# A change to a kernel

A Trainium2 kernel in raw Bass for eight cores. Each change is traced through the code before it is run; then its result is given, and at the end why.

## The inputs

From the reference program:

~~~python
D_MODEL = 2048
BATCH = 1
SEQ = 512
DEPTH = 1
GRID_W = 64
CTX_LEN = 256
EPS = 1e-6
NEG_INF = -1e30
NA_HEADS = 16
NA_HEAD_DIM = 64
NA_WIDTH = NA_HEADS * NA_HEAD_DIM
NA_WIN_H = 8
NA_WIN_W = 16
NA_QBLOCK_W = 16
NA_BAND_W = NA_QBLOCK_W + NA_WIN_W
NA_SCALE = NA_HEAD_DIM ** -0.5
MLA_HEADS = 8
MLA_NOPE_DIM = 128
MLA_ROPE_DIM = 64
MLA_V_DIM = 128
MLA_WIDTH = MLA_HEADS * MLA_V_DIM
MLA_Q_RANK = 768
MLA_KV_RANK = 512
MLA_Q_BLOCK = 128
MLA_SCALE = (MLA_NOPE_DIM + MLA_ROPE_DIM) ** -0.5
ROPE_THETA = 10000.0
PEER_HEADS = 8
PEER_N_KEYS = 128
PEER_N_EXPERTS = PEER_N_KEYS * PEER_N_KEYS
PEER_KEY_DIM = 256
PEER_TOPK = 16
PEER_TOKEN_BLOCK = 128
IN_SPLITS = (NA_WIDTH, NA_WIDTH, NA_WIDTH, MLA_Q_RANK, MLA_KV_RANK, MLA_ROPE_DIM, D_MODEL, D_MODEL)
IN_COLS = sum(IN_SPLITS)
kernel_name = 'hybrid_natten_mla_peer_dit_block'
_drawn_inputs = setup_inputs
def setup_inputs(seed: int = 0) -> dict:
    key = jax.random.key(seed)
    ks = jax.random.split(key, 24)
    f32 = jnp.float32
    L = DEPTH
    def nrm(k, shape, scale):
        return jax.random.normal(k, shape, f32) * scale
    def gain(k, shape):
        return 1.0 + 0.1 * jax.random.normal(k, shape, f32)
    return {
        'x': nrm(ks[0], (BATCH, SEQ, D_MODEL), 1.0),
        'c': nrm(ks[1], (BATCH, D_MODEL), 1.0),
        'ctx': nrm(ks[2], (BATCH, CTX_LEN, D_MODEL), 1.0),
        'c_ctx': nrm(ks[3], (D_MODEL,), 1.0),
        'w_ada': nrm(ks[4], (L, D_MODEL, 6 * D_MODEL), 0.5 * D_MODEL ** -0.5),
        'b_ada': nrm(ks[5], (L, 6 * D_MODEL), 0.01),
        'g_pre_mix': gain(ks[6], (L, D_MODEL)),
        'g_post_mix': gain(ks[7], (L, D_MODEL)),
        'g_pre_ffn': gain(ks[8], (L, D_MODEL)),
        'g_post_ffn': gain(ks[9], (L, D_MODEL)),
        'w_in': nrm(ks[10], (L, D_MODEL, IN_COLS), D_MODEL ** -0.5),
        'na_rpb': nrm(ks[11], (L, NA_HEADS, 2 * NA_WIN_H - 1, 2 * NA_WIN_W - 1), 0.1),
        'mla_g_q': gain(ks[12], (L, MLA_Q_RANK)),
        'mla_w_q_b': nrm(ks[13], (L, MLA_Q_RANK, MLA_HEADS * (MLA_NOPE_DIM + MLA_ROPE_DIM)), MLA_Q_RANK ** -0.5),
        'mla_g_kv': gain(ks[14], (L, MLA_KV_RANK)),
        'mla_w_kv_b': nrm(ks[15], (L, MLA_KV_RANK, MLA_HEADS * (MLA_NOPE_DIM + MLA_V_DIM)), MLA_KV_RANK ** -0.5),
        'w_branch_a': nrm(ks[16], (L, NA_WIDTH, D_MODEL), NA_WIDTH ** -0.5),
        'w_branch_b': nrm(ks[17], (L, MLA_WIDTH, D_MODEL), MLA_WIDTH ** -0.5),
        'w_out': nrm(ks[18], (L, D_MODEL, D_MODEL), D_MODEL ** -0.5),
        'peer_w_query': nrm(ks[19], (L, D_MODEL, PEER_HEADS * PEER_KEY_DIM), D_MODEL ** -0.5),
        'peer_subkeys': nrm(ks[20], (L, PEER_HEADS, 2, PEER_N_KEYS, PEER_KEY_DIM // 2), (PEER_KEY_DIM // 2) ** -0.5),
        'peer_u': nrm(ks[21], (L, PEER_N_EXPERTS, D_MODEL), D_MODEL ** -0.5),
        'peer_v': nrm(ks[22], (L, PEER_N_EXPERTS, D_MODEL), (PEER_HEADS * PEER_TOPK) ** -0.5),
    }
def setup_inputs(seed=0):
    import zlib
    import numpy as np
    out = dict(_drawn_inputs(seed))
    spreads = {}
    factors = {}
    for name, (base, spread) in spreads.items():
        noise = np.random.default_rng([zlib.crc32(name.encode()), seed]).standard_normal(out[name].shape)
        drawn = base * np.exp(spread * noise) if base else spread * noise
        out[name] = jnp.asarray(drawn.astype(out[name].dtype))
    for name, factor in factors.items():
        out[name] = (out[name] * factor).astype(out[name].dtype)
    return out
~~~

## The kernel

This version passes the check below. Parts that the changes do not touch are left out, as marked.

~~~python
import numpy as np
import concourse.bass as bass
from concourse import mybir
F32 = mybir.dt.float32
F32R = mybir.dt.float32r
U32 = mybir.dt.uint32
ALU = mybir.AluOpType
ACT = mybir.ActivationFunctionType
AX = mybir.AxisListType
NCORES = 8
P = 128
D = 2048
KD = D // P
OWN = 64
ROWS, GRID_W = 8, 64
COLS = GRID_W // NCORES
BAND = 24 * ROWS
CTX = 256
NKV = BAND + CTX
# ... lines 20 to 25 left out
RANK = 512
NRC = RANK // P
QRANK = 768
PAIRS = 8
# ... lines 30 to 40 stand in the diff
MOD_UNITS = tuple(KD // r for r in MOD_ROWS)
FILL = [("ada2", u) for u in range(ADA2)] + [("gt2_dve", u) for u in range(GT2_DVE)]
SIZE = {"mod0": 2048, "mod1": 2048, "mod2": 2048, "mod3": 1536, "ckv": 1024, "kpe": 1024, "ka": 2048, "va": 2048, "qa": 2048, "cq": 1536, "gate": 2048,
        "qb": 1536, "wkn": 2048, "wv": 1024, "wa": 2048, "wb": 2048, "wo": 2048, "wq": 2048, "gt2": 2048,
        "ada2": 2048, "gt2_dve": 2048}
def unit_order():
    units, fill = [], iter(FILL)
    def take(name, *ids):
        units.extend((name, i) for i in ids)
    def filler(n):
        units.extend(next(fill) for _ in range(n))
# ... lines 52 to 70 left out
    for i in range(3):
        take("qa", 2 * i, 2 * i + 1)
        take("ka", 5 + i)
        filler(2)
    take("qa", 6, 7)
    for i in range(4):
        take("va", i)
# ... lines 78 to 101 stand in the diff
    take("wa", *range(4, 8))
    take("wb", *range(4, 8))
    take("wo", *range(16))
    take("wq", *range(16))
    take("gt2", *range(GT2_UNITS))
    return units
NA_GATES = dict(zip((0, 2, 3, 4, 5, 6, 7, 8), range(8, 24, 2)))
ML_UNITS = [("gate", 24), ("gate", 26), ("gate", 28), ("gate", 30), ("wa", 0), ("wa", 2)]
UNITS = unit_order()
AT = {u: n for n, u in enumerate(UNITS)}
PE_UNITS = [u for u in UNITS if u not in FILL]
# ... lines 113 to 121 stand in the diff
        pe_free.append(max([PE_AT[u] + 1 for u in under if u in PE_AT], default=0))
        fill_free.append(max([FILL.index(u) + 1 for u in under if u not in PE_AT], default=0))
        places.append(at)
# ... lines 125 to 130 stand in the diff
FILL_CQ = 20
N_VEC = 58
VEC_B, VEC_PRE, VEC_GQ, VEC_GKV = 0, 32, 48, 54
U_SLOTS = V_SLOTS = 7
# ... lines 135 to 141 left out
def build(nc, a):
    m = {}
    def region(at, *spec):
        for name, shape, dt in spec:
            n = (4 * int(np.prod(shape[1:])) + 31) // 32 * 32
            m[name] = nc.alloc_sbuf_tensor_at(name, shape, dt, offset=at)
            at += n
        assert at <= nc.sbuf_usable_end, (spec[0][0], at, nc.sbuf_usable_end)
        return at
    fixed = region(16512,
                   ("ident", [P, P], F32), ("ones", [P, P], F32), ("halves", [P, P], F32),
                   ("iota", [P, 16], F32), ("vecs", [P, N_VEC], F32), ("cvec", [P, 2 * KD], F32), ("csig", [P, 2 * KD], F32),
                   ("csilu", [P, 2 * KD + 32], F32), ("c1", [P, KD], F32), ("mod1", [P, 32, 2], F32), ("scale1", [P, KD, 2], F32),
                   ("eps", [P, 1], F32), ("ckv_ss", [P, 8], F32), ("ckv_root", [P, 8], F32), ("ckv_rs", [P, 8], F32),
                   ("ss", [P, 8], F32), ("root", [P, 8], F32), ("rs", [P, 8], F32),
                   ("nmax", [P, 16], F32), ("nraw", [P, 4], F32), ("rsum", [P, 16], F32), ("rinv", [P, 16], F32),
# ... lines 158 to 165 stand in the diff
    region(rest_at, ("x_rest", [P, KD, TC - NKV], F32))
    assert kv_at + 16896 >= region(kv_at, ("sq", [P, 2, TC], F32), ("xsum", [P, TC], F32), ("xroot", [P, TC], F32), ("xrs", [P, TC], F32),
           ("mrow", [P, 384], F32))
    assert kv_at + 4 * PAIRS * NKV + 14336 >= region(
        kv_at + 16896, ("kpe", [P, NKV], F32), ("kpe_s", [P, NKV], F32), ("key_cos", [P, NKV], F32), ("key_sin", [P, NKV], F32))
    region(rest_at + 4096, ("qn", [P, 512], F32))
    region(rest_at, ("qz", [P, PAIRS, 2, OWN], F32), ("qa_sb", [P, 512], F32), ("cqn", [P, 384], F32), ("cqT", [P, 6, OWN], F32),
           ("qnT", [P, MPAIRS, P], F32), ("qpe", [P, MPAIRS, 64], F32),
# ... lines 174 to 185 stand in the diff
    pq_at = kv_at + 6 * 4096
    region(ckv_at, ("subk", [P, 16, P], F32), ("q_sb", [P, 2, 512], F32), ("qT", [P, 8, P], F32), ("sc", [P, 8, P], F32),
           ("cand", [P, 2, 256], F32), ("cand2", [P, 4, P], F32))
    region(x_at,
# ... lines 190 to 207 left out
    M = type("M", (), m)
    ps = nc.alloc_psum_tensor("ps", [P, 8, 512], F32)
    psf = ps[:, :, :].rearrange("p b n -> p (b n)")
    sem = nc.alloc_semaphore
    w_ld = [sem(f"w_loaded{i}") for i in range(W_SEMS)]
    unit_done = sem("unit_done")
# ... lines 214 to 221 stand in the diff
         "eps_ready", "c_sigmoid_ready", "c_silu_ready", "x_squares", "x_squares_added", "x_square_sums", "x_root_ready",
         "x_rs_ready", "x_normed", "mod_rows_ready", "mod_columns", "mod1_ready", "scale1_ready", "h_even_ready",
         "h_odd_ready", "h_own_ready"))
# ... lines 225 to 233 stand in the diff
     ml_rinv, ml_p, ml_t, ml_pT, ml_pv, ml_olat, ob_ok) = (sem(n) for n in (
         "na_bias_masked", "na_scores", "na_biased", "na_max_ready", "na_exp_ready", "na_rinv_ready", "na_probs",
# ... lines 236 to 249 stand in the diff
    half = lambda h: slice(OWN * h, OWN * h + OWN)
    def parts(k):
        return (M.x_kv[:, k, 0:BAND], 0), (M.x_kv[:, k, BAND:NKV], 1), (M.x_rest[:, k, :], 0)
    with nc.Block() as block:
        @block.sync
        def _(sp):
            sp.dma_start(M.cvec[:, :], a["cvec"]).then_inc(c_ld, 16)
            for g in range(MOD_GROUPS):
                ks = slice(4 * g, 4 * g + 4)
# ... lines 259 to 275 stand in the diff
            sp.dma_start(a["out"], M.out[:, :, :]).then_inc(out_st, 16)
            sp.wait_ge(out_st, 16)
        @block.gpsimd
        def _(pool):
            pool.memset(M.acc[:, :, :], 0.0).then_inc(acc_zero, 1)
            pool.wait_ge(acc_zero, 1)
            pool.memset(M.kpe[:, :], 0.0).then_inc(kpe_zero, 1)
            pool.dma_start(M.acc[0:1, 0:3, :].rearrange("p s n -> p (s n)"), a["b_ada2"]).then_inc(acc_ld, 16)
# ... lines 284 to 288 left out
            for t in range(OWN + 2):
                if t == N_EARLY:
                    pool.wait_ge(unit_done, done("gt2", GT2_UNITS - 1))
# ... lines 292 to 295 left out
                if t >= 2:
                    if t - 2 >= V_SLOTS:
                        pool.wait_ge(pv_ok, t - 2 - V_SLOTS + 1)
                    gather(t - 2, v_slot, v_ld, "peer_v")
        @block.scalar
        def _(act):
            for name in ("ones", "ident", "vecs", "halves", "iota", "own_rope", "swap"):
                act.dma_start(m[name][:], a[name]).then_inc(const_ld, 16)
            for name in ("key_cos", "key_sin"):
                act.dma_start(m[name][:, :], a[name]).then_inc(kt_ld, 16)
            act.wait_ge(c_ld, 16)
            act.activation(M.csig[:, :], M.cvec[:, :], ACT.Sigmoid).then_inc(csig_ok, 1)
            for k in range(KD):
# ... lines 309 to 313 left out
                act.activation(M.sq[:, k % 2, NKV:TC], M.x_rest[:, k, :], ACT.Square).then_inc(sq_ok, 1)
            act.wait_ge(ss_ok, 1)
            act.wait_ge(eps_ok, 1)
            act.activation(M.xroot[:, :], psf[:, 1024:1024 + TC], ACT.Sqrt, bias=M.eps[:, 0:1], scale=1.0 / D).then_inc(xroot_ok, 1)
            for g in range(MOD_GROUPS):
                k0, k1 = MOD_CHUNKS[g]
                act.wait_ge(unit_done, done(f"mod{g}", MOD_UNITS[g] - 1))
                if g:
                    act.wait_ge(cols_ok, g)
                act.activation(M.mrow[:, 0:64 * (k1 - k0)], ps[:, 7, 0:64 * (k1 - k0)], ACT.Copy).then_inc(rows_ok, 1)
# ... lines 324 to 330 left out
            act.wait_ge(unit_done, done("ckv", 7))
            for c in range(NCH):
                act.activation(M.ckv_tok[:, c, :], ps[:, c, :], ACT.Square, accum_out=M.ckv_ss[:, c:c + 1]).then_inc(ckv_sq, 1)
# ... lines 334 to 337 left out
            for c in range(NCH):
                act.activation(M.ckv_tok[:, c, :], ps[:, c, :], ACT.Copy, scale=M.ckv_rs[:, c:c + 1]).then_inc(ckv_ok, 1)
            def k_copy(b):
                act.wait_ge(unit_done, done("ka", b))
                act.activation(M.kT[:, b, :], ps[:, K_BANKS[b % 2], 0:NKV], ACT.Copy).then_inc(k_ok, 1)
# ... lines 343 to 347 left out
            act.wait_ge(unit_done, done("kpe", 0))
            act.dma_start(M.bias[:, :, :], a["bias"]).then_inc(na_ld, 16)
            act.dma_start(M.mask[:, :], a["mask"]).then_inc(na_ld, 16)
# ... lines 351 to 359 left out
            def v_copy(g):
                act.wait_ge(unit_done, done("va", 4 * g + 3))
                act.activation(M.val[:, :, 512 * g:512 * g + 512], ps[:, 1:4, :], ACT.Copy)
                act.activation(M.val_end[:, g, :], ps[:, 4, 0:256], ACT.Copy).then_inc(v_ok, 1)
            act.wait_ge(unit_done, done("qa", 7))
            act.activation(M.qa_sb[:, :], ps[:, 5, :], ACT.Copy).then_inc(qa_ok, 1)
            act.wait_ge(qa_t, 1)
            act.wait_ge(qz_zero, 1)
            for p in range(2):
                z = half(p)
                last = act.activation(M.qz[z, :, p, :].rearrange("p (h c) t -> p h c t", h=2),
                                      ps[z, 0, :].rearrange("p (c h t) -> p h c t", h=2, t=OWN), ACT.Copy, scale=NA_SCALE)
# ... lines 372 to 378 stand in the diff
            act.activation(M.cqn[:, :], ps[:, 6, 0:384], ACT.Copy, scale=M.rs[:, 0:1]).then_inc(cqn_ok, 1)
            act.wait_ge(cq_t, 1)
            for c in range(6):
                last = act.activation(M.cqT[:, c, :], ps[:, 0, P * (c % 3) + OWN * (c // 3):P * (c % 3) + OWN * (c // 3) + OWN], ACT.Copy,
                                      scale=M.vecs[:, VEC_GQ + c:VEC_GQ + c + 1])
            last.then_inc(cqT_ok, 1)
            act.wait_ge(unit_done, done("qb", 5))
            act.activation(M.qn[:, :], ps[:, 5, :], ACT.Copy).then_inc(qb_ok, 1)
            v_copy(1)
            def gate_copy(b):
                act.wait_ge(unit_done, done("gate", 8 * b + 7))
                act.activation(M.sg[:, b // 2, b % 2, :], ps[:, GATE_BANKS[b], :], ACT.Copy).then_inc(gate_ok, 1)
            act.wait_ge(q_t, 1)
# ... lines 392 to 397 stand in the diff
                act.activation(M.na_p[:, s % 2, :], ps[:, 6 * (s % 2), 0:NKV], ACT.Exp, bias=M.nmax[:, s:s + 1],
                               accum_out=M.rsum[:, s:s + 1]).then_inc(na_exp, 1)
            def na_pT_(s):
                act.wait_ge(na_t, s + 1)
                b = 3 + 2 * (s % 2)
                act.activation(M.na_pT[:, s % 2, 0:3, :], ps[:, b, 0:384].rearrange("p (c n) -> p c n", n=P), ACT.Copy)
                act.activation(M.na_pT[half(s % 4 // 2), s % 2, 3, :], ps[half(s % 4 // 2), b, 384:512], ACT.Copy).then_inc(na_pT, 1)
# ... lines 405 to 415 left out
            for c in range(MPAIRS):
                if c % 2:
                    act.wait_ge(unit_done, done("wkn", c // 2))
# ... lines 419 to 422 left out
            for s in range(MPAIRS + 3):
                if s == 4:
                    gate_copy(3)
                if s < MPAIRS:
# ... lines 427 to 429 left out
                    act.activation(M.ml_p[:, s % 2, :], psf[:, 1024 * (s % 2) + 64:1024 * (s % 2) + 64 + TC], ACT.Exp,
                                   bias=M.nmax[:, 8 + s:9 + s], scale=MLA_SCALE, accum_out=M.rsum[:, 8 + s:9 + s]).then_inc(ml_exp, 1)
# ... lines 432 to 437 left out
            for j in range(2):
                act.wait_ge(y_t, j + 1)
                for h in range(2):
                    last = act.activation(M.yT[:, 8 * j + 4 * h:8 * j + 4 * h + 4, :],
# ... lines 442 to 452 stand in the diff
                act.wait_ge(h2_t, j + 1)
                for h in range(2):
                    last = act.activation(M.h2T[:, 8 * j + 4 * h:8 * j + 4 * h + 4, :],
                                          ps[:, 4 + j, :].rearrange("p (c h t) -> p h c t", h=2, t=OWN)[:, h], ACT.Copy)
                last.then_inc(h2T_ok, 1)
            act.activation(M.h2_hi[:, :, :], M.h2[:, :, :], ACT.Copy).then_inc(h2_hi_ok, 1)
            act.activation(M.ident_r[:, :], M.ident[:, :], ACT.Copy).then_inc(ident_r_ok, 1)
            for j in range(2):
                act.wait_ge(unit_done, done("wq", 8 * j + 7))
                act.activation(M.q_sb[:, j, :], ps[:, 6 + j, :], ACT.Copy).then_inc(q_ok, 1)
# ... lines 463 to 466 left out
                act.activation(M.sc[:, 4 * j:4 * j + 4, :], ps[:, j, :].rearrange("p (c n) -> p c n", n=P), ACT.Copy
                               ).then_inc(sc_ok, 1)
            act.wait_ge(te_ok, 2)
            act.activation(M.tex[:, :, :], M.te[:, :, :], ACT.Exp).then_inc(tex_ok, 1)
            for b in range(OWN // BATCH):
                act.wait_ge(dsum_ok, b + 1)
# ... lines 473 to 479 stand in the diff
        def _(dve):
            dve.memset(M.eps[:, :], EPS).then_inc(eps_ok, 1)
            dve.memset(M.csilu[:, 2 * KD:], 0.0).then_inc(csilu_ok, 1)
# ... lines 483 to 487 left out
            for k in range(KD):
                dve.wait_ge(sq_ok, k + 1)
                dve.wait_ge(sq_sum, k + 1)
                dve.tensor_tensor(M.xsum[:, :], M.xsum[:, :], M.sq[:, k % 2, :], ALU.add).then_inc(sq_sum, 1)
# ... lines 492 to 495 left out
            def fill(n):
                for u in range(taken[0], taken[0] + n):
                    at, (k, section) = AT[FILL[u]], (u % KD, u // KD)
                    dve.wait_ge(w_ld[at % W_SEMS], 16 * (at // W_SEMS + 1))
                    if u:
                        dve.wait_ge(fill_used, u)
                    dve.scalar_tensor_tensor(M.acc[:, section, :], M.w[:, PLACE[at]:PLACE[at] + D], M.c1[:, k:k + 1],
                                             M.acc[:, section, :], ALU.mult, ALU.add).then_inc(fill_used, 1)
                taken[0] += n
            def x_normed(k0, k1):
                for k in range(k0, k1):
                    dve.tensor_tensor(M.x_kv[:, k, :], M.x_kv[:, k, :], M.xrs[:, 0:NKV], ALU.mult)
                    dve.tensor_tensor(M.x_rest[:, k, :], M.x_rest[:, k, :], M.xrs[:, NKV:TC], ALU.mult).then_inc(xn_ok, 1)
            dve.wait_ge(const_ld, 16 * 7)
            dve.wait_ge(csilu_ok, 3)
            dve.wait_ge(acc_ld, 16)
            x_normed(0, 2)
            for g in range(MOD_GROUPS):
# ... lines 514 to 518 left out
                for t in range(2):
                    dve.tensor_tensor(M.mod1[:, KD * t + k0:KD * t + k1, :].rearrange("p (j n) c -> p j n c", j=2),
                                      ps[:, 6, 0:64 * (k1 - k0)].rearrange("p (n t j r) -> p t j n r", t=2, j=2, r=32)[:, t, :, :, 0:2],
                                      M.vecs[:, VEC_B + KD * t + k0:VEC_B + KD * t + k1].rearrange("p (j n) -> p j n", j=2)
                                      .unsqueeze(3).to_broadcast([P, 2, (k1 - k0) // 2, 2]), ALU.add).then_inc(mod1_ok, 1)
                dve.wait_ge(mod1_ok, 2 * g + 2)
                dve.scalar_tensor_tensor(M.scale1[:, k0:k1, :], M.mod1[:, KD + k0:KD + k1, :], 1.0,
                                         M.vecs[:, VEC_PRE + k0:VEC_PRE + k1].unsqueeze(2).to_broadcast([P, k1 - k0, 2]),
                                         ALU.add, ALU.mult).then_inc(scale1_ok, 1)
# ... lines 528 to 535 left out
            dve.tensor_copy(M.h_own[:, :, :], M.x_kv[:, :, 0:OWN]).then_inc(h_own_ok, 1)
# ... lines 537 to 540 left out
            def rope(out, src, tmp, cos, sin, mul, mul_n, ok):
                x1, x2 = src[:, :, 0:32], src[:, :, 32:64]
# ... lines 543 to 548 left out
                dve.tensor_tensor(out[:, :, 32:64], out[:, :, 32:64], tmp[1], ALU.add).then_inc(ok, 1)
            dve.wait_ge(unit_done, done("kpe", 0))
            dve.wait_ge(kpe_zero, 1)
            dve.tensor_copy(M.kpe[half(0), :], ps[half(0), 6, 0:NKV])
            dve.tensor_copy(M.kpe[half(1), 0:TC - NKV], ps[half(1), 6, 0:TC - NKV]).then_inc(kpe_ok, 1)
            dve.memset(M.qz[:, :, :, :], 0.0).then_inc(qz_zero, 1)
            fill(FILL_KPT)
            dve.wait_ge(kpe_ok, 1)
            dve.wait_ge(kt_ld, 32)
            dve.tensor_tensor(M.kpT[:, :], M.kpe[:, :], M.key_cos[:, :], ALU.mult)
            dve.wait_ge(kp_t, 1)
            dve.tensor_tensor(M.kpe_s[:, :], ps[:, 6, 0:NKV], M.key_sin[:, :], ALU.mult).then_inc(kp_mul, 1)
            dve.wait_ge(kp_mul, 1)
            dve.tensor_tensor(M.kpT[:, :], M.kpT[:, :], M.kpe_s[:, :], ALU.add).then_inc(kpT_ok, 1)
            dve.wait_ge(na_ld, 32)
            dve.tensor_tensor(M.bias[:, :, :], M.bias[:, :, :], M.mask[:, :].unsqueeze(1).to_broadcast([P, PAIRS, BAND]),
                              ALU.add).then_inc(bm_ok, 1)
            fill(FILL_CQ)
            dve.wait_ge(root_ok, 1)
            dve.reciprocal(M.rs[:, 0:1], M.root[:, 0:1]).then_inc(rs_ok, 1)
            fill(ADA2 + GT2_EARLY - taken[0])
            dve.wait_ge(unit_done, done("qb", 5))
# ... lines 571 to 577 stand in the diff
                dve.wait_ge(rinv, n)
                dve.tensor_scalar(p, p, M.rinv[:, col:col + 1], None, ALU.mult).then_inc(probs, 1)
            dve.wait_ge(bm_ok, 1)
            for s in range(PAIRS + 2):
                if s < PAIRS:
                    b = 6 * (s % 2)
                    dve.wait_ge(na_s, s + 1)
                    dve.tensor_tensor(ps[:, b, 0:BAND], ps[:, b, 0:BAND], M.bias[:, s, :], ALU.add).then_inc(na_add, 1)
                    dve.wait_ge(na_add, s + 1)
                    dve.tensor_reduce(M.nmax[:, s:s + 1], ps[:, b, 0:NKV], AX.X, ALU.max, negate=True).then_inc(na_max, 1)
                    softmax_norm(M.na_p[:, s % 2, :], na_exp, s + 1, s, na_rinv, na_p)
                if s >= 2:
                    dve.wait_ge(na_pv, s - 1)
# ... lines 591 to 593 left out
            for s in range(MPAIRS + 3):
# ... lines 595 to 601 left out
                if 2 <= s < MPAIRS + 2:
                    dve.wait_ge(ml_pv, s - 1)
                    dve.tensor_tensor(M.olat[:, s % 2, :, :], ps[:, 7, :].rearrange("p (r n) -> p r n", n=P),
                                      M.vecs[:, VEC_GKV:VEC_GKV + NRC].unsqueeze(2).to_broadcast([P, NRC, P]), ALU.mult
                                      ).then_inc(ml_olat, 1)
                if s >= 3:
# ... lines 608 to 616 stand in the diff
            dve.tensor_copy(M.shift2[:, :, :], ps[:, 5:7, :]).then_inc(conv_ok, 1)
            dve.wait_ge(sig_ok, 1)
            for j in range(2):
                dve.wait_ge(unit_done, done("wb", 4 * j + 3))
                for i in range(2):
                    dve.tensor_tensor(M.sg[:, i, j, :], M.sg[:, i, j, :], ps[:, BRANCH_BANKS[j][i], :], ALU.mult).then_inc(y_part, 1)
                dve.wait_ge(y_part, 2 * j + 2)
                dve.tensor_tensor(M.y[:, j, :], M.sg[:, 0, j, :], M.sg[:, 1, j, :], ALU.add).then_inc(y_ok, 1)
# ... lines 625 to 628 left out
            dve.wait_ge(root_ok, 2)
            dve.reciprocal(M.rs[:, 1:2], M.root[:, 1:2]).then_inc(rs_ok, 1)
            dve.wait_ge(rs_ok, 2)
            dve.wait_ge(conv_ok, 3)
            dve.scalar_tensor_tensor(M.zn[:, :, :], ps[:, 2:4, :], M.rs[:, 1:2], M.g1[:, :, :], ALU.mult, ALU.mult).then_inc(zn_ok, 1)
            dve.wait_ge(zn_ok, 1)
            dve.tensor_tensor(M.x1[:, :, :], M.xo[:, :, :], M.zn[:, :, :], ALU.add).then_inc(x1_ok, 1)
            dve.wait_ge(root_ok, 3)
            dve.reciprocal(M.rs[:, 2:3], M.root[:, 2:3]).then_inc(rs_ok, 1)
            dve.wait_ge(rs_ok, 3)
            dve.scalar_tensor_tensor(M.h2[:, :, :], M.x1[:, :, :], M.rs[:, 2:3], M.scale2[:, :, :], ALU.mult, ALU.mult).then_inc(h2n_ok, 1)
            dve.wait_ge(h2n_ok, 1)
            dve.tensor_tensor(M.h2[:, :, :], M.h2[:, :, :], M.shift2[:, :, :], ALU.add).then_inc(h2_ok, 1)
            dve.wait_ge(h2_hi_ok, 1)
            dve.tensor_tensor(M.h2_lo[:, :, :], M.h2[:, :, :], M.h2_hi[:, :, :].bitcast(F32), ALU.subtract).then_inc(h2_lo_ok, 1)
# ... lines 644 to 710 left out
            def weigh(b):
                ts = slice(BATCH * b, BATCH * b + BATCH)
                dve.wait_ge(gelu_ok, b + 1)
                diagonal = M.wz[:, :, :].rearrange("p t s -> p (t s)")[:, BATCH * b * (OWN + 1):(BATCH * (b + 1) - 1) * (OWN + 1) + 1:OWN + 1]
                dve.tensor_tensor(diagonal, M.eact[:, ts], M.gateT[:, ts], ALU.mult).then_inc(wz_ok, 1)
            dve.wait_ge(gateT_ok, 1)
            dve.wait_ge(wz_zero, 1)
            for t in range(OWN):
                dve.wait_ge(u_ld[t % U_SLOTS], 16 * (t // U_SLOTS + 1))
                for j in range(2):
# ... lines 721 to 724 left out
                    dve.scalar_tensor_tensor(rows, rows, 1.0, psf[:, 512 * b:512 * b + 1024], ALU.mult, ALU.mult,
                                             accum_out=M.dots[:, t, j:j + 1]).then_inc(dot_ok, 1)
                if t % BATCH == BATCH - 1:
                    dve.wait_ge(dot_ok, 2 * t + 2)
                    ts = slice(t - BATCH + 1, t + 1)
                    dve.tensor_tensor(M.dsum[:, ts], M.dots[:, ts, 0], M.dots[:, ts, 1], ALU.add).then_inc(dsum_ok, 1)
                if t % BATCH == 0 and t:
# ... lines 732 to 737 stand in the diff
                    last.then_inc(gt2_rows_ok, 1)
                if t in (GT2_AT + 4, GT2_AT + 8):
                    j = (t - GT2_AT) // 4 - 1
                    dve.wait_ge(gt2_mm, j + 1)
                    dve.tensor_tensor(M.gate2[:, j, :], ps[:, 2 + j, :], M.gate2[:, j, :], ALU.mult).then_inc(gate2_ok, 1)
            weigh(OWN // BATCH - 1)
            dve.wait_ge(root_ok, 4)
            dve.reciprocal(M.rs[:, 3:4], M.root[:, 3:4]).then_inc(rs_ok, 1)
            dve.wait_ge(rs_ok, 4)
            dve.wait_ge(gate2_ok, 2)
            dve.scalar_tensor_tensor(M.zn[:, :, :], ps[:, 0:2, :], M.rs[:, 3:4], M.gate2[:, :, :], ALU.mult, ALU.mult).then_inc(f_n, 1)
            dve.wait_ge(f_n, 1)
            dve.tensor_tensor(M.out[:, :, :], M.x1[:, :, :], M.zn[:, :, :], ALU.add).then_inc(out_ok, 1)
        @block.tensor
        def _(pe):
            def w_ready(name, i):
                n = AT[name, i]
                pe.wait_ge(w_ld[n % W_SEMS], 16 * (n // W_SEMS + 1))
                return M.w[:, PLACE[n]:PLACE[n] + SIZE[name]]
            def rows(bank, name, i, xT, k0, first, last, width=512):
# ... lines 758 to 763 left out
                t.then_inc(unit_done, 1)
            def mod_unit(g, i):
# ... lines 766 to 774 left out
                t.then_inc(unit_done, 1)
# ... lines 776 to 788 left out
            def ckv_unit(u):
# ... lines 790 to 796 left out
                t.then_inc(unit_done, 1)
            def kpe_unit():
# ... lines 799 to 802 left out
                t.then_inc(unit_done, 1)
            pe.wait_ge(sq_sum, KD + 1)
            pe.wait_ge(const_ld, 16 * 7)
            pe.matmul(ps[:, 2, :], M.ones[:, :], M.xsum[:, 0:512], start=True, stop=True)
            pe.matmul(ps[:, 3, 0:TC - 512], M.ones[:, :], M.xsum[:, 512:TC], start=True, stop=True).then_inc(ss_ok, 1)
# ... lines 808 to 837 left out
            def k_block(b):
# ... lines 839 to 846 left out
                t.then_inc(unit_done, 1)
            def ckvT(r):
                if r >= 2:
                    pe.wait_ge(ckvT_ok, r - 1)
                for c in range(NCH):
                    at = 512 * (1 + 2 * (r % 2)) + P * c
# ... lines 853 to 862 left out
            pe.matmul(ps[:, 6, 0:NKV], M.swap[:, :], M.kpe[:, :], start=True, stop=True).then_inc(kp_t, 1)
# ... lines 864 to 870 left out
            def square_sum(col, bank):
                pe.matmul(ps[:, bank, 0:1], M.halves[:, :], M.ss[:, col:col + 1], start=True, stop=True).then_inc(ssum_mm, 1)
            def v_unit(n):
# ... lines 874 to 883 left out
                t.then_inc(unit_done, 1)
            def qb_unit(i):
# ... lines 886 to 891 left out
                t.then_inc(unit_done, 1)
# ... lines 893 to 907 left out
            pe.wait_ge(qa_ok, 1)
            pe.wait_ge(k_ok, PAIRS)
            for c in range(4):
                t = pe.transpose(ps[:, 0, P * c:P * c + P], M.qa_sb[:, P * c:P * c + P], M.ident[:, :])
            t.then_inc(qa_t, 1)
            for i in range(2, 4):
                v_unit(i)
# ... lines 915 to 921 stand in the diff
            v_unit(5)
            pe.wait_ge(cqn_ok, 1)
            pe.wait_ge(qz_ok, 1)
            for c in range(3):
                t = pe.transpose(ps[:, 0, P * c:P * c + P], M.cqn[:, P * c:P * c + P], M.ident[:, :])
            t.then_inc(cq_t, 1)
            pe.wait_ge(root_ok, 1)
            pe.wait_ge(cqT_ok, 1)
# ... lines 930 to 939 left out
            pe.wait_ge(qb_ok, 1)
            pe.wait_ge(v_ok, 2)
            for c in range(MPAIRS):
                t = pe.transpose(ps[:, 1, P * c:P * c + P], M.qn[:, P * c:P * c + P], M.ident[:, :])
            t.then_inc(q_t, 1)
            pe.wait_ge(qp_ok, 1)
            for c in range(MPAIRS):
# ... lines 947 to 953 stand in the diff
                    pe.matmul(ps[:, 6 * (s % 2), 0:NKV], M.qz[:, s, :, :].rearrange("p h t -> p (h t)"), M.kT[:, s, :],
                              start=True, stop=True).then_inc(na_s, 1)
                if s in NA_GATES:
                    gate_unit(NA_GATES[s])
                    gate_unit(NA_GATES[s] + 1)
                if 1 <= s <= PAIRS:
                    q = s - 1
                    pe.wait_ge(na_p, q + 1)
                    if q >= 2:
                        pe.wait_ge(na_pT, q - 1)
# ... lines 964 to 967 left out
                if s >= 2:
                    q = s - 2
                    pe.wait_ge(na_pT, q + 1)
                    if q == 0:
                        pe.wait_ge(qnT_ok, 1)
# ... lines 973 to 980 left out
                    t.then_inc(na_pv, 1)
            for c in range(MPAIRS):
# ... lines 983 to 987 left out
                t.then_inc(unit_done if c % 2 else abs_mm, 1)
            pe.wait_ge(na_o, PAIRS)
            for s in range(MPAIRS + 3):
# ... lines 991 to 1029 left out
                if s >= 3:
# ... lines 1031 to 1035 left out
                        pe.wait_ge(ob_ok, q)
                    for h in range(2):
                        for r in range(NRC):
                            t = pe.matmul(ps[:, 6, 256 + OWN * h:256 + OWN * h + OWN], wv[:, r, h, :],
# ... lines 1040 to 1050 stand in the diff
                for c in range(4):
                    t = pe.transpose(ps[:, bank, P * c:P * c + P], x[:, j, P * c:P * c + P], M.ident[:, :])
                t.then_inc(sem_done, 1)
            mod2_rows(0, 2)
# ... lines 1055 to 1062 left out
            pe.wait_ge(y_ok, 1)
# ... lines 1064 to 1067 left out
            pe.wait_ge(yT_ok, 1)
            pe.wait_ge(conv_ok, 3)
            rows(2, "wo", 0, M.yT, 0, True, False)
            rows(2, "wo", 1, M.yT, 2, False, False)
            pe.wait_ge(y_ok, 2)
            transposed(M.y, 1, 6, y_t)
            rows(2, "wo", 2, M.yT, 4, False, False)
            rows(2, "wo", 3, M.yT, 6, False, False)
            pe.wait_ge(yT_ok, 2)
            for i in range(4, 8):
# ... lines 1078 to 1086 stand in the diff
                transposed(M.h2, j, 4 + j, h2_t)
            pe.wait_ge(subk_ld, 16)
            for j in range(2):
                for i in range(8):
                    pe.wait_ge(h2T_ok, i // 4 + 1)
                    rows(6 + j, "wq", 8 * j + i, M.h2T, 2 * i, i == 0, i == 7)
                pe.wait_ge(q_ok, j + 1)
                pe.wait_ge(root_ok, 3)
                transposed(M.q_sb, j, 2 + j, pq_t)
                pe.wait_ge(qT_ok, j + 1)
                for c in range(4):
                    for h in range(2):
                        head = 4 * j + 2 * (c // 2) + h
# ... lines 1100 to 1113 stand in the diff
                for i in range(2):
                    t = pe.matmul(ps[half(i), 4 + x + 2 * i, 0:OWN], sel[half(i), :, :].rearrange("p c e -> p (c e)"),
                                  M.ident[half(i), half(i)], start=True, stop=True)
# ... lines 1117 to 1132 left out
            def add_rows(t):
                pe.wait_ge(wz_ok, t // BATCH + 1)
                pe.wait_ge(v_ld[t % V_SLOTS], 16 * (t // V_SLOTS + 1))
                for j in range(2):
                    for h in range(2):
                        at = 1024 * j + 512 * h
                        last = pe.matmul(ps[half(h), j, :], M.wz[:, t, :], v_slot[t % V_SLOTS][:, at:at + 512],
                                         start=(t == 0), stop=(t == OWN - 1))
                last.then_inc(pv_ok, 1)
            pe.wait_ge(ident_r_ok, 1)
            pe.wait_ge(h2_lo_ok, 1)
            pe.wait_ge(gateT_ok, 1)
            for t in range(OWN):
                spread(t, 0)
# ... lines 1147 to 1153 stand in the diff
                                         start=True, stop=True)
                    last.then_inc(gt2_mm, 1)
                if t > BATCH:
# ... lines 1157 to 1163 stand in the diff
def core_tokens(c):
    own = list(range(COLS * c, COLS * c + COLS))
    start = min(max(COLS * c - 8, 0), GRID_W - BAND // ROWS)
    band = [x for x in range(start, start + BAND // ROWS) if x not in own]
# ... lines 1168 to 1213 left out
def core_arrays(core, x, ctx, na_rpb):
    own, band, rest = core_tokens(core)
    index = lambda t: t[:, 0] * GRID_W + t[:, 1]
# ... lines 1217 to 1221 left out
    still = np.stack([np.ones((CTX, 32)), np.zeros((CTX, 32))]).astype(np.float32)
# ... lines 1223 to 1259 left out
~~~

## The check

Each version is built for the chip and then run in the instruction-level simulator with its race detector on. The run must end, and the outputs must be finite and agree with the reference within bounds. A version can fail by a data race, a semaphore race, a deadlock, NaN or inf, wrong values, a read of memory that it has not written, or a refusal by the build. The simulator fills memory that was never written with NaN and refuses most reads of bytes that still belong to an earlier tile. The race detector takes semaphore waits and drains, with what follows from them, as order. Queue order serves between TensorE's matmuls and transposes, except in the row-tile case below; on another engine it does not order a compute instruction's write after an earlier compute instruction's read, whatever the distance. It also counts as data races, when nothing orders them, two engines on one PSUM bank and 32-partition quadrant, reads included; two matmuls from different row tiles of one tiling mode into one bank and quadrant; and two Pool instructions in which different Q7 cores both read or both write the same 16 partitions, the cores being counted from each operand's start partition. A wait on an engine's compute instruction covers its earlier compute instructions. Most reads of SBUF or PSUM bytes last written under another tensor's name are refused, padding included.

## Change 1, to the kernel above

~~~diff
--- before.py
+++ after.py
@@ -30,11 +30,11 @@
 MPAIRS = 4
 NEXP = 16384
 ADA2, GT2_DVE = 48, 8
-GT2_EARLY, GT2_MID = 2, 4
+GT2_EARLY = 6
 GT2_UNITS = KD - GT2_DVE
 GT2_LATE = 2
-RING = 16384
-W_SEMS = 12
+RING, RING_ALL = 16384, 24576
+W_SEMS = 13
 MOD_CHUNKS = ((0, 2), (2, 6), (6, 10), (10, 16))
 MOD_GROUPS = len(MOD_CHUNKS)
 MOD_ROWS = (4, 2, 2, 1)
@@ -78,24 +78,23 @@
         filler(3)
         take("cq", 2 * i, 2 * i + 1)
     take("va", 4)
+    filler(2)
     take("gate", 0, 1, 2, 3)
-    filler(1)
+    filler(2)
     take("va", 5)
-    filler(1)
+    filler(2)
     take("qb", 0, 1, 2, 3)
     take("va", 6)
-    filler(1)
+    filler(2)
     take("qb", 4, 5)
     take("gate", 4, 5)
     take("va", 7)
-    filler(1)
     take("gate", *range(6, 24))
     take("wkn", 0, 1)
     for s in range(7):
         if s < len(ML_UNITS):
             name, i = ML_UNITS[s]
             take(name, i, i + 1)
-            filler(1 if s < GT2_DVE - GT2_MID else 0)
         if s >= 3:
             take("wv", s - 3)
     take("wb", *range(4))
@@ -113,9 +112,11 @@
 PE_AT = {u: n for n, u in enumerate(PE_UNITS)}
 def ring_places():
     at, places, pe_free, fill_free = 0, [], [], []
+    first_late, first_gt2 = AT["gate", 8], AT["gt2", 0]
     for n, (name, _) in enumerate(UNITS):
         size = SIZE[name]
-        if at + size > RING:
+        late = first_late <= n < first_gt2
+        if at + size > (RING_ALL if late else RING):
             at = 0
         under = [UNITS[m] for m in range(n) if places[m] < at + size and at < places[m] + SIZE[UNITS[m][0]]]
         under += UNITS[max(n - W_SEMS, 0):max(n - W_SEMS + 1, 0)]
@@ -125,6 +126,7 @@
         at += size
     return places, pe_free, fill_free
 PLACE, PE_FREE, FILL_FREE = ring_places()
+FIRST_LATE = UNITS[[at + SIZE[u[0]] > RING for at, u in zip(PLACE, UNITS)].index(True)]
 FILL_CKV = 12
 FILL_KPE = 3
 FILL_KPT = 12
@@ -158,8 +160,9 @@
                    ("own_rope", [P, 2, 32], F32), ("swap", [P, P], F32),
                    ("h_own", [P, KD, OWN], F32))
     ring = fixed
-    acc_at = region(ring, ("w", [P, RING], F32))
-    ckv_at = region(acc_at, ("acc", [P, 4, D], F32))
+    ckv_at = region(ring, ("w", [P, RING_ALL], F32))
+    acc_at = ring + 4 * RING
+    assert ckv_at == region(acc_at, ("acc", [P, 4, D], F32))
     kv_at = region(ckv_at, ("ckv_tok", [P, NCH, RANK], F32), ("ckvT", [P, NRC, TC], F32), ("kpT", [P, NKV], F32))
     x_at = region(kv_at, ("kT", [P, PAIRS, NKV], F32), ("val", [P, 3, 1024], F32), ("val_end", [P, 2, 256], F32))
     rest_at = region(x_at, ("x_kv", [P, KD, NKV], F32))
@@ -174,12 +177,13 @@
            ("qpe_t", [P, 2, MPAIRS, 32], F32), ("qpT", [P, MPAIRS, P], F32),
            ("bias", [P, PAIRS, BAND], F32), ("mask", [P, BAND], F32))
     vec_at = region(x_at, ("oaT", [P, PAIRS, OWN], F32), ("obT", [P, 8, OWN], F32), ("sg", [P, 2, 2, 512], F32))
-    assert rest_at >= region(vec_at, ("na_p", [P, 2, NKV], F32), ("na_pT", [P, 2, 4, P], F32))
+    assert vec_at + 8192 >= region(vec_at, ("na_p", [P, 2, NKV], F32), ("na_pT", [P, 2, 4, P], F32))
     region(kv_at, ("q_abs", [P, MPAIRS, NRC, P], F32), ("ml_p", [P, 2, TC], F32), ("ml_pT", [P, 2, NCH, P], F32),
            ("olat", [P, 2, NRC, P], F32))
-    row_at = region(vec_at, ("g1", [P, 2, 512], F32), ("scale2", [P, 2, 512], F32), ("gate2", [P, 2, 512], F32),
-                    ("xo", [P, 2, 512], F32), ("shift2", [P, 2, 512], F32))
-    sel_at = region(row_at, ("gt2_rows", [P, 512], F32))
+    row_at = region(vec_at, ("g1", [P, 2, 512], F32), ("scale2", [P, 2, 512], F32))
+    assert rest_at >= region(row_at, ("mod_rows", [P, 4, 512], F32))
+    region(rest_at, ("shift2", [P, 2, 512], F32), ("gate2", [P, 2, 512], F32), ("xo", [P, 2, 512], F32))
+    sel_at = region(rest_at + 15360, ("gt2_rows", [P, 512], F32))
     region(vec_at + 4 * 4096, ("out", [P, 2, 512], F32))
     region(kv_at, ("y", [P, 2, 512], F32), ("yT", [P, KD, OWN], F32), ("zn", [P, 2, 512], F32), ("x1", [P, 2, 512], F32),
            ("h2", [P, 2, 512], F32), ("h2T", [P, KD, OWN], F32))
@@ -214,8 +218,8 @@
     u_ld = [sem(f"u_rows_loaded{i}") for i in range(U_SLOTS)]
     v_ld = [sem(f"v_rows_loaded{i}") for i in range(V_SLOTS)]
     x_ld = [sem(f"x_loaded{g}") for g in range(MOD_GROUPS)]
-    (c_ld, const_ld, kt_ld, acc_zero, acc_ld, fill_used, na_ld, c_stage_ld, subk_ld, out_st) = (sem(n) for n in (
-        "c_loaded", "consts_loaded", "key_tables_loaded", "sums_cleared", "sums_seeded", "filler_added",
+    (c_ld, const_ld, kt_ld, acc_zero, acc_ld, fill_used, acc_mm, mod_rows_ok, na_ld, c_stage_ld, subk_ld, out_st) = (sem(n) for n in (
+        "c_loaded", "consts_loaded", "key_tables_loaded", "sums_cleared", "sums_seeded", "filler_added", "filler_reduced", "filler_rows",
         "na_inputs_loaded", "late_inputs_loaded", "subkeys_loaded", "out_stored"))
     (eps_ok, csig_ok, csilu_ok, sq_ok, sq_sum, ss_ok, xroot_ok, xrs_ok, xn_ok, rows_ok, cols_ok, mod1_ok, scale1_ok,
      h_even, h_odd, h_own_ok) = (sem(n) for n in (
@@ -225,9 +229,9 @@
     (ckv_sq, ckv_root_ok, ckv_rs_ok, ckv_ok, kpe_zero, kpe_ok, ckv_t, ckvT_ok, kp_t, kp_mul, kpT_ok, k_ok, v_ok, conv_mm, conv_ok) = (sem(n) for n in (
          "ckv_squares", "ckv_root", "ckv_rs", "ckv_normed", "key_rope_cleared", "key_rope_copied", "ckv_transposed",
          "ckvT_ready", "key_rope_swapped", "key_rope_parts", "kpT_ready", "k_ready", "v_ready", "mod2_rows", "mod2_copied"))
-    (qa_ok, qa_t, qz_zero, qz_ok, cq_sq, ssum_mm, root_ok, rs_ok, cqn_ok, cq_t, cqT_ok, qb_ok, q_t, qnT_ok, qp_mul, qp_ok,
+    (qa_ok, qa_t, qz_zero, qz_ok, sq_ready, ssum_mm, root_ok, rs_ok, cqn_ok, cq_t, cqT_ok, qb_ok, q_t, qnT_ok, qp_mul, qp_ok,
      qp_t, qpT_ok, gate_ok, sig_ok) = (sem(n) for n in (
-         "qa_copied", "qa_transposed", "qz_cleared", "qz_ready", "cq_squares", "square_sums", "roots", "rs_ready", "cq_normed",
+         "qa_copied", "qa_transposed", "qz_cleared", "qz_ready", "row_squares", "square_sums", "roots", "rs_ready", "cq_normed",
          "cq_transposed", "cqT_ready", "qb_copied", "qn_transposed", "qnT_ready", "q_rope_parts", "q_rope_ready",
          "q_rope_transposed", "qpT_ready", "gates_copied", "gates_ready"))
     (bm_ok, na_s, na_add, na_max, na_exp, na_rinv, na_p, na_t, na_pT, na_pv, na_o, abs_mm, abs_ok, ml_s, ml_raw, ml_max, ml_exp,
@@ -236,14 +240,14 @@
          "na_transposed", "na_probsT", "na_values", "na_out", "q_absorbed", "q_abs_ready", "ml_scores", "ml_max_raw",
          "ml_max_ready", "ml_exp_ready", "ml_rinv_ready", "ml_probs", "ml_transposed", "ml_probsT", "ml_latent_values",
          "ml_latent_copied", "ml_out"))
-    (y_part, y_ok, y_t, yT_ok, z_sq, zn_ok, x1_ok, x1_sq, h2_ok, h2n_ok, h2_hi_ok, h2_lo_ok, h2_t, h2T_ok, gt2_rows_ok, gt2_mm, gate2_ok) = (
-        sem(n) for n in ("branches_gated", "y_ready", "y_transposed", "yT_ready", "z_squares", "z_normed", "x1_ready",
-                         "x1_squares", "h2_ready", "h2_normed", "h2_hi_ready", "h2_lo_ready", "h2_transposed", "h2T_ready", "gate2_rows", "gate2_spread", "gate2_ready"))
+    (y_part, y_ok, y_t, yT_ok, zn_ok, x1_ok, h2_ok, h2n_ok, h2_hi_ok, h2_lo_ok, h2_t, h2T_ok, gt2_rows_ok, gt2_mm, gate2_ok) = (
+        sem(n) for n in ("branches_gated", "y_ready", "y_transposed", "yT_ready", "z_normed", "x1_ready",
+                         "h2_ready", "h2_normed", "h2_hi_ready", "h2_lo_ready", "h2_transposed", "h2T_ready", "gate2_rows", "gate2_spread", "gate2_ready"))
     (q_ok, pq_t, qT_ok, sc_mm, sc_ok, tk, te_ok, tex_ok, sel_ok, sel_t, idx_ok, gateT_ok, wz_zero, ident_r_ok, bc, dot_ok,
-     dsum_ok, gelu_ok, wz_ok, pv_ok, f_sq, f_n, out_ok) = (sem(n) for n in (
+     dsum_ok, gelu_ok, wz_ok, pv_ok, f_n, out_ok) = (sem(n) for n in (
          "query_copied", "query_transposed", "queryT_ready", "key_scores", "key_scores_copied", "topk_step", "top_scores_ready",
          "top_exp_ready", "choice_ready", "choice_transposed", "expert_rows_ready", "expert_gates_ready", "weights_cleared",
-         "ident_r_ready", "h2_rows_spread", "dots_ready", "dots_added", "gelu_ready", "weights_ready", "rows_added", "ffn_squares",
+         "ident_r_ready", "h2_rows_spread", "dots_ready", "dots_added", "gelu_ready", "weights_ready", "rows_added",
          "ffn_normed", "out_ready"))
     def done(unit, i):
         return PE_AT[unit, i] + 1
@@ -259,17 +263,19 @@
                 sp.dma_start(M.x_kv[:, ks, :], a["x_kvT"][:, ks, :]).then_inc(x_ld[g], 16)
                 sp.dma_start(M.x_rest[:, ks, :], a["x_restT"][:, ks, :]).then_inc(x_ld[g], 16)
             for n, (name, i) in enumerate(UNITS):
+                if (name, i) == FIRST_LATE:
+                    sp.wait_ge(mod_rows_ok, 4)
                 if PE_FREE[n]:
                     sp.wait_ge(unit_done, PE_FREE[n])
                 if FILL_FREE[n]:
                     sp.wait_ge(fill_used, FILL_FREE[n])
                 sp.dma_start(M.w[:, PLACE[n]:PLACE[n] + SIZE[name]], a[name][i]).then_inc(w_ld[n % W_SEMS], 16)
-                if (name, i) == ("wa", 0):
-                    sp.wait_ge(na_pv, PAIRS)
+                if (name, i) == ("wb", 0):
+                    sp.wait_ge(unit_done, done("wkn", 1))
                     for t in ("g1", "scale2", "gate2", "xo"):
                         sp.dma_start(m[t][:, :, :], a[t]).then_inc(c_stage_ld, 16)
                     sp.dma_start(M.gt2_rows[:, :], a["b_gt2"]).then_inc(c_stage_ld, 16)
-                if (name, i) == ("wa", 7):
+                if (name, i) == ("wo", 3):
                     sp.wait_ge(ml_pv, MPAIRS)
                     sp.dma_start(M.subk[:, :, :], a["subk"]).then_inc(subk_ld, 16)
             sp.wait_ge(out_ok, 1)
@@ -372,7 +378,7 @@
             last.then_inc(qz_ok, 1)
             v_copy(0)
             act.wait_ge(unit_done, done("cq", 7))
-            act.activation(M.cqn[:, :], ps[:, 6, 0:384], ACT.Square, accum_out=M.ss[:, 0:1]).then_inc(cq_sq, 1)
+            act.activation(M.cqn[:, :], ps[:, 6, 0:384], ACT.Square, accum_out=M.ss[:, 0:1]).then_inc(sq_ready, 1)
             act.wait_ge(ssum_mm, 1)
             act.activation(M.root[:, 0:1], ps[:, 5, 0:1], ACT.Sqrt, bias=M.eps[:, 0:1], scale=1.0 / QRANK).then_inc(root_ok, 1)
             act.wait_ge(rs_ok, 1)
@@ -392,6 +398,9 @@
             act.activation(M.qnT[:, :, :], ps[:, 1, :].rearrange("p (c n) -> p c n", n=P), ACT.Copy).then_inc(qnT_ok, 1)
             act.wait_ge(qp_t, 1)
             act.activation(M.qpT[:, :, :], ps[:, 2, :].rearrange("p (c n) -> p c n", n=P), ACT.Copy).then_inc(qpT_ok, 1)
+            for s in range(4):
+                act.wait_ge(acc_mm, s + 1)
+                act.activation(M.mod_rows[:, s, :], ps[:, 3 + s, :], ACT.Copy).then_inc(mod_rows_ok, 1)
             gate_copy(0)
             def na_exp_(s):
                 act.wait_ge(na_max, s + 1)
@@ -442,11 +451,11 @@
                                           ps[:, 5 + j, :].rearrange("p (c h t) -> p h c t", h=2, t=OWN)[:, h], ACT.Copy)
                 last.then_inc(yT_ok, 1)
             act.wait_ge(unit_done, done("wo", 15))
-            act.activation(M.zn[:, :, :], ps[:, 2:4, :], ACT.Square, accum_out=M.ss[:, 1:2]).then_inc(z_sq, 1)
+            act.activation(M.zn[:, :, :], ps[:, 2:4, :], ACT.Square, accum_out=M.ss[:, 1:2]).then_inc(sq_ready, 1)
             act.wait_ge(ssum_mm, 2)
             act.activation(M.root[:, 1:2], ps[:, 0, 0:1], ACT.Sqrt, bias=M.eps[:, 0:1], scale=1.0 / D).then_inc(root_ok, 1)
             act.wait_ge(x1_ok, 1)
-            act.activation(M.h2[:, :, :], M.x1[:, :, :], ACT.Square, accum_out=M.ss[:, 2:3]).then_inc(x1_sq, 1)
+            act.activation(M.h2[:, :, :], M.x1[:, :, :], ACT.Square, accum_out=M.ss[:, 2:3]).then_inc(sq_ready, 1)
             act.wait_ge(ssum_mm, 3)
             act.activation(M.root[:, 2:3], ps[:, 1, 0:1], ACT.Sqrt, bias=M.eps[:, 0:1], scale=1.0 / D).then_inc(root_ok, 1)
             for j in range(2):
@@ -473,7 +482,7 @@
                 ts = slice(BATCH * b, BATCH * b + BATCH)
                 act.activation(M.eact[:, ts], M.dsum[:, ts], ACT.Gelu).then_inc(gelu_ok, 1)
             act.wait_ge(pv_ok, OWN)
-            act.activation(M.zn[:, :, :], ps[:, 0:2, :], ACT.Square, accum_out=M.ss[:, 3:4]).then_inc(f_sq, 1)
+            act.activation(M.zn[:, :, :], ps[:, 0:2, :], ACT.Square, accum_out=M.ss[:, 3:4]).then_inc(sq_ready, 1)
             act.wait_ge(ssum_mm, 4)
             act.activation(M.root[:, 3:4], ps[:, 2, 0:1], ACT.Sqrt, bias=M.eps[:, 0:1], scale=1.0 / D).then_inc(root_ok, 1)
         @block.vector
@@ -571,7 +580,7 @@
             rope(M.qpe, ps[:, 6, 0:256].rearrange("p (c n) -> p c n", n=64), [M.qpe_t[:, i] for i in range(2)],
                  M.own_rope[:, 0, :].unsqueeze(1).to_broadcast([P, MPAIRS, 32]),
                  M.own_rope[:, 1, :].unsqueeze(1).to_broadcast([P, MPAIRS, 32]), qp_mul, 1, qp_ok)
-            fill(GT2_MID - GT2_EARLY)
+            fill(GT2_DVE - GT2_EARLY)
             def softmax_norm(p, exp, n, col, rinv, probs):
                 dve.wait_ge(exp, n)
                 dve.reciprocal(M.rinv[:, col:col + 1], M.rsum[:, col:col + 1]).then_inc(rinv, 1)
@@ -608,9 +617,8 @@
                     dve.wait_ge(unit_done, done("wv", s - 3))
                     dve.tensor_copy(M.obT[:, 2 * (s - 3):2 * (s - 3) + 2, :],
                                     ps[:, 6, 256:384].rearrange("p (h t) -> p h t", t=OWN)).then_inc(ob_ok, 1)
-                if GT2_MID + s < GT2_DVE:
-                    fill(1)
             dve.wait_ge(c_stage_ld, 16 * 5)
+            dve.tensor_tensor(M.gt2_rows[:, :], M.gt2_rows[:, :], M.mod_rows[:, 3, :], ALU.add).then_inc(gt2_rows_ok, 1)
             dve.wait_ge(conv_mm, 1)
             dve.tensor_tensor(M.g1[:, :, :], ps[:, 2:4, :], M.g1[:, :, :], ALU.mult).then_inc(conv_ok, 1)
             dve.wait_ge(conv_mm, 2)
@@ -732,6 +740,7 @@
                     weigh(t // BATCH - 1)
                 if t == GT2_AT:
                     dve.wait_ge(unit_done, done("gt2", GT2_UNITS - 1))
+                    dve.wait_ge(gt2_rows_ok, 1)
                     for q in range(4):
                         r = slice(32 * q, 32 * q + 1)
                         last = dve.tensor_tensor(M.gt2_rows[r, :], M.gt2_rows[r, :], ps[r, 3, :], ALU.add)
@@ -915,7 +924,7 @@
                 own_unit(6, "cq", 2 * i, 384)
                 own_unit(6, "cq", 2 * i + 1, 384)
             v_unit(4)
-            pe.wait_ge(cq_sq, 1)
+            pe.wait_ge(sq_ready, 1)
             square_sum(0, 5)
             for i in range(4):
                 gate_unit(i)
@@ -947,7 +956,14 @@
                 for h in range(2):
                     t = pe.matmul(ps[half(h), 2, P * c:P * c + P], M.qpe[:, c, :], M.ident[:, :], start=True, stop=True)
             t.then_inc(qp_t, 1)
+            for s in range(4):
+                pe.wait_ge(fill_used, min(KD * (s + 1), len(FILL)))
+                for q in range(4):
+                    t = pe.matmul(ps[32 * q:32 * q + 32, 3 + s, :], M.ones[:, 0:32], M.acc[:, s, 512 * q:512 * q + 512], start=True, stop=True)
+                t.then_inc(acc_mm, 1)
             for s in range(PAIRS + 2):
+                if s == 0:
+                    pe.wait_ge(mod_rows_ok, 4)
                 if s < PAIRS:
                     if s >= 2:
                         pe.wait_ge(na_exp, s - 1)
@@ -1040,11 +1056,10 @@
                                           M.olat[:, q % 2, r, half(h)], start=(r == 0), stop=(r == NRC - 1))
                     t.then_inc(unit_done, 1)
             def mod2_rows(section, bank):
-                pe.wait_ge(fill_used, KD * (section + 1))
                 for j in range(2):
                     for h in range(2):
-                        at = 1024 * j + 512 * h
-                        t = pe.matmul(ps[half(h), bank + j, :], M.ones[:, 0:OWN], M.acc[:, section, at:at + 512],
+                        q = 32 * (2 * j + h)
+                        t = pe.matmul(ps[half(h), bank + j, :], M.ident[:, q:q + 1].to_broadcast([P, OWN]), M.mod_rows[:, section, :],
                                       start=True, stop=True)
                 t.then_inc(conv_mm, 1)
             def transposed(x, j, bank, sem_done):
@@ -1078,9 +1093,9 @@
                 rows(2, "wo", i, M.yT, 2 * i, False, i == 7)
             for i in range(8):
                 rows(3, "wo", 8 + i, M.yT, 2 * i, i == 0, i == 7)
-            pe.wait_ge(z_sq, 1)
+            pe.wait_ge(sq_ready, 2)
             square_sum(1, 0)
-            pe.wait_ge(x1_sq, 1)
+            pe.wait_ge(sq_ready, 3)
             square_sum(2, 1)
             pe.wait_ge(h2_ok, 1)
             for j in range(2):
@@ -1100,14 +1115,11 @@
                         t = pe.matmul(ps[half(h), j, P * c:P * c + P], M.qT[:, 4 * j + c, half(h)], M.subk[:, 2 * head + c % 2, :],
                                       start=True, stop=True)
                 t.then_inc(sc_mm, 1)
-            pe.wait_ge(fill_used, len(FILL))
-            for q in range(4):
-                pe.matmul(ps[32 * q:32 * q + 1, 3, :], M.ones[:, 0:1], M.acc[:, 3, 512 * q:512 * q + 512], start=True, stop=False)
             def gt2_unit(i):
                 w, k = w_ready("gt2", i), GT2_DVE + i
                 for q in range(4):
                     t = pe.matmul(ps[32 * q:32 * q + 1, 3, :], M.c1[:, k:k + 1], w[:, 512 * q:512 * q + 512],
-                                  start=False, stop=(k == KD - 1))
+                                  start=(i == 0), stop=(k == KD - 1))
                 t.then_inc(unit_done, 1)
             def choice(x, sel):
                 pe.wait_ge(sel_ok, x + 1)
@@ -1147,7 +1159,7 @@
                 spread(t, 1)
                 if t in (GT2_AT + 3, GT2_AT + 7):
                     j = (t - GT2_AT) // 4
-                    pe.wait_ge(gt2_rows_ok, 1)
+                    pe.wait_ge(gt2_rows_ok, 2)
                     for h in range(2):
                         q = 32 * (2 * j + h)
                         last = pe.matmul(ps[half(h), 2 + j, :], M.ident[:, q:q + 1].to_broadcast([P, OWN]), M.gt2_rows[:, :],
@@ -1157,7 +1169,7 @@
                     add_rows(t - BATCH - 1)
             for t in range(OWN - BATCH - 1, OWN):
                 add_rows(t)
-            pe.wait_ge(f_sq, 1)
+            pe.wait_ge(sq_ready, 4)
             square_sum(3, 2)
 def row_form(x):
     return np.ascontiguousarray(x.reshape(OWN, 2, 2, 512).transpose(2, 0, 1, 3).reshape(P, 2, 512))
~~~

### Trace

1. Hunks in order.
- Constants: `GT2_EARLY = 6`, no `GT2_MID`, `RING_ALL = 24576`, `W_SEMS = 13`.
- `unit_order`: fillers move ahead of `qb` 4.
- `ring_places`: a larger bound for late units, plus `FIRST_LATE`.
- Regions: `w` grows over `acc`; `mod_rows` is new; `gate2`, `xo`, `gt2_rows`, `sel_at` move.
- Semaphores: `acc_mm`, `mod_rows_ok` added; four square semaphores become `sq_ready`.
- SP: a wait before `FIRST_LATE`; the staged loads and `subk` move.
- ACT: four copies, banks 3 to 6, into `mod_rows`.
- DVE: fills are regrouped; `gt2_rows` takes section 3 early.
- PE: sums of `acc` in banks 3 to 6; `mod2_rows` reads `mod_rows`; `gt2_unit` starts its own group; waits change.

2. Do the fillers still number 56? Removed: four single fillers and four in the `s` loop, 8 in all. Added: 2+2+2+2, also 8. DVE runs `fill(ADA2 + GT2_EARLY - taken[0])` up to 54, then `fill(GT2_DVE - GT2_EARLY)`, which is 2. Total 56, equal to `len(FILL)`. `PE_UNITS` keeps its order, since only fillers moved.

3. Can loading deadlock? Order around the change: 48 fillers, `va 4`, fillers 48-49, gates 0-3, 50-51, `va 5`, 52-53, `qb` 0-3, `va 6`, 54-55, `qb` 4-5. The printed fills up to `FILL_CQ` sum to 12+3+12+20 = 47, all before `va 4`. DVE then waits for `root_ok` 1, which needs only `cq` and `va 4`. Next it takes fillers through index 53, and the units before those need PE only up to `va 5`. Then it waits for `qb 5`. The ring holds eight units of 2048, so `qb` 4 and 5, which directly follow fillers 54 and 55, do not lie on them. Fillers 54-55 run after `rope` with no further PE wait. No cycle appears.

4. `W_SEMS = 13`: is a load semaphore reused early? `under += UNITS[max(n - W_SEMS, 0):...]` includes unit n-13, so SP waits for its consumer. Only one load per semaphore is in flight.

5. `w` over `acc`. `acc_at` is ring + 65536, and `acc` takes 32768 bytes, ending at ring + 98304 = 4·24576. The equality assert holds. A unit reaching past 16384 words exists only from `gate 8` on, and SP first does `sp.wait_ge(mod_rows_ok, 4)`. That follows ACT's `acc_mm` wait 4, the PE reads, and `fill_used` 48 then 56. So Pool's seeding, DVE's writes and PE's reads all precede the DMA. PE reaches these sums without any unit from `gate 8` on: `NA_GATES` uses 8 first at s = 0, after them. At `gt2` 0 the bound returns to 16384.

6. Is `acc` still read later? `mod2_rows` now reads `mod_rows`, and the reads before `gt2_unit` are removed. None are left in the printed lines.

7. The sums: four matmuls per s, K = 128, M = 32, output `ps[32*q:32*q + 32, 3 + s, :]`. These are different column tiles of one row tile; each `start=True` clears its own quadrant only, as the Trainium skill's PSUM page states. All 128 partitions are written, so ACT's full copy reads valid data. N = 512 fits one bank.

8. Who last used banks 3 to 6? Banks 3 and 4: `v_copy(1)`, covered by `pe.wait_ge(v_ok, 2)`. Bank 5: the `qn` copy, covered by `qb_ok`. Bank 6: DVE `rope`, covered by `qp_ok`. `gate_copy(0)` now comes after the sums, so do gates 0-7 sit in one of these banks? `GATE_BANKS` is left out. During that accumulation `v` fills 1-4, `cq`/`qb` use 5 and 6 and transposes use 0, leaving 7. Afterwards s = 0 writes bank 6 only after `pe.wait_ge(mod_rows_ok, 4)`.

9. `mod_rows` bytes. `vec_at` = x_at+12288, `row_at` = x_at+20480, end x_at+28672 = `rest_at`; the assert holds with equality. It lies on `x_kv`, whose value reads ended before `v_ok` 2. `na_p` and `na_pT` take 3584+4096 = 7680, under 8192, so they do not reach it.

10. Values: row 32(2j+h) of section s holds columns from 1024j+512h. `M.ident[:, q:q + 1].to_broadcast([P, OWN])` with q = 32·(2j+h) picks exactly that row, as the old `at` did. Section 3 is added on SBUF, and the `gt2` sum now starts with `start=(i == 0)` per quadrant, so it is counted once.

11. DVE reads `mod_rows[:, 3, :]` without waiting on `mod_rows_ok`. Is that ordered? DVE waited for `na_s` 1, which PE issued after its wait for `mod_rows_ok` 4. The order follows.

12. The staged loads now wait only for `unit_done, done("wkn", 1)`. That is c = 3 of the absorb loop, after all NA value matmuls.
- `g1`, `scale2` cover `na_p`, `na_pT`; their last PE reads are earlier.
- `gate2` (rest+4096..8192) covers `qn`, `cqn` and part of `cqT`.
- `xo` (8192..12288) covers the rest of `cqT`, `qnT` (9216..11264) and `qpe`. `qnT`'s last use would be the absorb loop itself; its body is left out.
- `gt2_rows` (15360..17408) covers `bias`; DVE's last bias read leads through `na_p` to PE.
- `qpT` (13312..15360), still needed by MLA scores, lies between and is untouched.

`shift2` (0..4096) covers `qz` and is written after MLA. `out` starts at vec_at+16384 = `rest_at`, over `shift2`, as before.

13. `sel_at` moves from rest+6144 to rest+17408. By addition: fixed ends at 24640, `ckv_at` 122944, `kv_at` 149312, `x_at` 177984, `rest_at` 206656, so `sel_at` = 224064. `mask` already reaches 228928. What sits at `sel_at` is in left-out lines, so at least 4864 bytes are known to be available, and the need is unseen. A residual build risk remains.

14. `gt2_rows_ok`: first increment at the early add, second after the four rows; DVE waits 1, PE waits 2, one incrementing engine. `sq_ready`: ACT increments 1 to 4, each separated by an `ssum_mm` wait, and PE waits 1, 2, 3, 4. Name lists: 12 and 12, 15 and 15. The semaphore total changes by +1+2-3 = 0.

15. `subk` after `("wo", 3)` waits for `ml_pv` 4. PE reaches it with units loaded earlier (gates, `wa`, `wv`), so SP does not block its own supplier. `wb 0` likewise follows `wkn 1` in the order, so the staged wait is satisfiable.

16. Weighing. No printed line yields a race, a cycle or a wrong value. The riskiest new access is the weight DMA over `acc`, closed by `sp.wait_ge(mod_rows_ok, 4)`; next is `xo` over `qnT`, closed by the wait on `wkn` 1. The open points are the space at `sel_at` and `GATE_BANKS`. The forecast is that the version passes, with a build refusal for space as the main alternative.

Verdict before the run: it passes the check (chance of passing: 83 in 100).

### Result

The version passed the check. It also gave the right result on a Trainium2 chip.

## Why change 1 passed

A near version deadlocked:

~~~text
DeadlockException: Deadlock detected!
simulate(): machine quiescent with 65 timeline(s) still parked — deadlock:
  core 0 I-1497: parked on SemWait { wait: SyncWait { sync_type: semaphore, id: 113, ant_name: Some("unit_done"), wait_mode: sem_ge_imm, wait_value: Some(89), wait_reg: None }, receive_overhead_ns: 8 }
  core 0 I-2042: parked on SemWait { wait: SyncWait { sync_type: semaphore, id: 196, ant_name: Some("na_scores"), wait_mode: sem_ge_imm, wait_value: Some(1), wait_reg: None }, receive_overhead_ns: 7 }
[cut]
~~~

From that version to this one:

~~~diff
--- before.py
+++ after.py
@@ -113,8 +113,8 @@
 def ring_places():
     at, places, pe_free, fill_free = 0, [], [], []
-    last_fill, first_gt2 = max(AT[u] for u in FILL), AT["gt2", 0]
+    first_late, first_gt2 = AT["gate", 8], AT["gt2", 0]
     for n, (name, _) in enumerate(UNITS):
         size = SIZE[name]
-        late = last_fill < n < first_gt2
+        late = first_late <= n < first_gt2
         if at + size > (RING_ALL if late else RING):
             at = 0
~~~

The easiest break is the new SP wait. Every load from `FIRST_LATE` on stands behind `sp.wait_ge(mod_rows_ok, 4)`. ACT gives that count only after PE has reduced `M.acc`, and PE reduces it only after `pe.wait_ge(v_ok, 2)`. No unit that PE needs before the sums may therefore lie past `RING`. `first_late = AT["gate", 8]` keeps this: the units up to `gate` 7 stay inside 16384 words, and `gate` 8 is first used at s = 0, after the sums.

The near version let units be late straight after the last filler, so `qb` 4 and 5, `gate` 4 to 7 and `va` 7 qualified. Its message fits: counting PE units (36 mod, 8 ckv, 1 kpe, 8 ka, 8 qa, 8 cq, 8 va, 6 qb, gates 0 to 5) gives 89 for `done("va", 7)`, which is ACT's wait in `v_copy(1)`. DVE was parked on `na_scores` 1, so it had passed `qb` 5. All fillers and `qb` 4 and 5 had thus been loaded, while `va` 7 was not done, and `gate` 6 and 7 are loaded after it; so the first unit past `RING` was `gate` 4, `gate` 5 or `va` 7. SP then waited for rows whose sums waited for that unit. The lines with SP's and PE's own waits are cut.

The deciding rule is in the code: SP issues its waits and loads in program order, so its wait must not depend on a load behind it.

The trace in hindsight. The forecast was right. Step 5 decided it: "PE reaches these sums without any unit from `gate 8` on", together with step 3's load order.

Step 8 is false in "s = 0 writes bank 6 only after": the score bank is `6 * (s % 2)`, so s = 0 writes bank 0 and bank 6 comes at s = 1. The same wait precedes both.

Step 8's gate bank, "leaving 7", was a guess about the unseen `GATE_BANKS`. Steps 12 and 16 relied on the unseen absorb loop for `qnT`, and where step 5's return to 16384 places `gt2` 0 was not worked out. The pass settles the space doubt at `sel_at` in step 13 and finds no race at those banks or in `qnT`.

To carry over. When a load queue gains a wait before reusing memory, list every unit the awaited work needs and check that each is loaded ahead of that wait, using where placement first crosses the old bound.
